# A change to a kernel

A Trainium2 kernel in raw Bass. Each change is traced through the code before it is run; then its result is given, and at the end why.

## The inputs

From the reference program:

~~~python
D_MODEL = 1024
BATCH = 1
SEQ = 512
DEPTH = 1
D_MIX = D_MODEL
HEAD_DIM = 64
D_ATTN = D_MIX // 2
N_HEADS = D_ATTN // HEAD_DIM
D_CONV = D_MIX - D_ATTN
D_IN = 3 * D_ATTN + 2 * D_CONV
CONV_WIDTH = 31
DILATED_BRANCHES = ((128, 1), (512, 4), (2048, 16))
ATTN_BLOCK = 128
N_GROUPS = 4
EXPERTS_PER_GROUP = 8
N_EXPERTS = N_GROUPS * EXPERTS_PER_GROUP
TOP_K_INNER = 2
D_EXPERT = D_MODEL // 2
MOE_BLOCK = 256
NORM_EPS = 1e-6
N_MOD = 6
CHUNK = 64
Q_BLOCK = 128
N_META = 16
SB_HEADS = 8
SB_HEAD_DIM = 64
GLA_HEADS = 4
GLA_HEAD_DK = 128
GLA_HEAD_DV = 256
GATE_RANK = 16
GATE_TAU = 16.0
D_FF = 2816
CONV_W = 3
N_BRANCHES = 2
EPS = 1e-6
SB_WIDTH = SB_HEADS * SB_HEAD_DIM
GLA_K_WIDTH = GLA_HEADS * GLA_HEAD_DK
GLA_V_WIDTH = GLA_HEADS * GLA_HEAD_DV
IN_WIDTHS = (SB_WIDTH, SB_WIDTH, SB_WIDTH, GLA_K_WIDTH, GLA_K_WIDTH, GLA_V_WIDTH, GLA_V_WIDTH, GATE_RANK, N_BRANCHES * D_MODEL)
_drawn_inputs = setup_inputs
def setup_inputs(seed=0):
    out = dict(first_inputs(seed))
    for name, value in second_inputs(seed + 1).items():
        if name != "x":
            out[name + "_2"] = value
    return out
def setup_inputs(seed=0):
    import zlib
    import numpy as np
    out = dict(_drawn_inputs(seed))
    spreads = {}
    factors = {'b_mod': 2.709,
     'g_norm1': 5.246,
     'conv_b': 8.0,
     'conv_ln_g': 7.401,
     'conv_ln_b': 7.242,
     'g_norm2': 3.135,
     'b_router_group': 8.0,
     'b_router_expert': 7.546,
     'gla_head_norm_2': 4.907,
     'norm_mix_post_2': 3.483,
     'norm_ffn_pre_2': 3.2,
     'conv_b_2': 5.098,
     'norm_ffn_post_2': 4.93}
    for name, (base, spread) in spreads.items():
        noise = np.random.default_rng([zlib.crc32(name.encode()), seed]).standard_normal(out[name].shape)
        drawn = base * np.exp(spread * noise) if base else spread * noise
        out[name] = __import__('jax').numpy.asarray(drawn.astype(out[name].dtype))
    for name, factor in factors.items():
        out[name] = (out[name] * factor).astype(out[name].dtype)
    return out
~~~

## The kernel

This version passes the check below. Parts that the changes do not touch are left out, as marked.

~~~python
import math
from contextlib import ExitStack
import concourse.bass as bass
from concourse import mybir
ALU = mybir.AluOpType
ACT = mybir.ActivationFunctionType
F32 = mybir.dt.float32
I32 = mybir.dt.int32
F32R = mybir.dt.float32r
U32 = mybir.dt.uint32
AX_X = mybir.AxisListType.X
P = 128
D = 1024
KT = D // P
SEQ = 512
TT = SEQ // P
META = 16
L2 = SEQ + META
HALF = L2 // 2
# ... lines 20 to 23 left out
HEADS, HD = 8, 64
# ... lines 25 to 31 left out
GH, DK, DV = 4, 128, 256
# ... lines 33 to 44 left out
def columns_chunk(w, c0, width=512):
# ... lines 46 to 49 left out
def build_program(nc, a, out):
    ctx = ExitStack()
    with ctx:
        fixed = 24070
        fixed_mem = ctx.enter_context(nc.sbuf_tensor("fixed", [P, fixed], F32))
        psum = ctx.enter_context(nc.psum_tensor("psum", [P, 8, 512], F32))
# ... lines 56 to 67 left out
        before = region(P)
        upto = region(P)
        future = region(P)
# ... lines 71 to 98 left out
        with nc.sbuf_tensor("first_block_memory", [P, 14576], F32) as arena:
# ... lines 100 to 119 left out
        with nc.sbuf_tensor("linear_memory", [P, 14410], F32) as arena:
# ... lines 121 to 126 left out
        g["xP"] = ctx.enter_context(nc.sbuf_tensor("mix_parts", [P, 2, KT, L2], F32R))[:, :, :, :]
        g["arena"] = ctx.enter_context(nc.sbuf_tensor("mix_memory", [P, 5960], F32))
# ... lines 129 to 132 left out
def col(g, name):
    at = 0
# ... lines 135 to 139 left out
MOD_SLOTS, COLUMN_SLOTS = 2, 4
def first_weights(g):
    w = g["a"]["w_in"][0]
    chunks, pieces = [], []
# ... lines 144 to 159 left out
class Mods:
    def __init__(self, g, arrived, column_arrived):
        at = RAW_SLOTS * RAW
# ... lines 163 to 172 left out
    def load(self, sp, c):
# ... lines 174 to 176 left out
        dst, src = columns_chunk(self.w, 512 * c)(self.slots[c % MOD_SLOTS])
# ... lines 178 to 185 left out
    step(dve.scalar_tensor_tensor(out=acc, in0=w[:, k, :], scalar=g["csil"][:, k:k + 1], in1=acc,
                                  op0=ALU.mult, op1=ALU.add))
# ... lines 188 to 200 left out
def input_projection(g):
    nc, a, psum, arena = g["nc"], g["a"], g["psum"], g["arena"]
# ... lines 203 to 235 left out
    with ExitStack() as cx:
# ... lines 237 to 245 left out
        ready, taken = sem("projection_in_psum"), sem("projection_taken")
        zeroed, dve_step, gated = sem("pads_zeroed"), sem("p1_dve_step"), sem("gated")
# ... lines 248 to 332 left out
        def _(act):
            def normed_row(k):
# ... lines 335 to 338 left out
                act.activation(hTP[:, 0, k, :], psum[:, 4 + k % 4, :], ACT.Identity, bias=modc[:, k:k + 1],
                               scale=A[:, k:k + 1]).then_inc(h_high, 1)
            def take(n):
                act.wait_ge(ready, n + 1)
                src, m = psum[:, n % 4 if n < 16 else 4 + n % 4, :], n % 4
                if n < 4:
                    act.activation(uT[:, m, TAPS - 1:TAPS - 1 + SEQ], src, ACT.Copy).then_inc(taken, 1)
                elif n < 8:
                    act.activation(y[:, m, :], src, ACT.Sigmoid).then_inc(taken, 1)
                elif n < 12:
                    act.activation(qT[:, m, :], src, ACT.Copy, scale=HD ** -0.5).then_inc(taken, 1)
                elif n < 16:
                    act.activation(kT[:, m, :], src, ACT.Copy).then_inc(taken, 1)
                else:
                    act.activation(v[:, m, :], src, ACT.Copy).then_inc(taken, 1)
            def spread_taps(s):
                steps = len(range(s, TAPS, SHIFTS))
                for c in range(P // GROUP):
                    act.activation(w4[GROUP * s:GROUP * s + GROUP, :, 0:steps, c],
                                   taps[GROUP * c:GROUP * c + GROUP, :, s::SHIFTS], ACT.Copy).then_inc(spread, 1)
            r = 0
            act.dma_start(c_rows[0:KT, :], a["c"].rearrange("a (k p) -> (a k) p", p=P)).then_inc(c_in, 16)
            for name, k in COLS:
                src = a[name].rearrange("a (k p) -> (a k) p", p=P)
                act.dma_start(rows1[r:r + k, :], src).then_inc(params, 16)
# ... lines 364 to 379 left out
            act.activation(g["cols1"], psum[:, COLS_BANK, 0:N_COLS], ACT.Copy).then_inc(cols_sb, 1)
            act.activation(bias_cols, psum[:, COLS_BANK, N_COLS:N1], ACT.Copy).then_inc(cols_sb, 1)
            act.activation(g["convw"], psum[:, COLS_BANK, N1:N1 + N2], ACT.Copy).then_inc(cols_sb, 1)
            act.activation(g["convw2"], psum[:, COLS_BANK, N1 + N2:N1 + N2 + N3], ACT.Copy).then_inc(cols_sb, 1)
# ... lines 384 to 386 left out
            act.activation(mod_rows, psum[:, MOD_BANK, :], ACT.Copy).then_inc(rows_sb, 1)
# ... lines 388 to 392 left out
            act.wait_ge(zeroed, 4)
# ... lines 394 to 399 left out
        def _(dve):
# ... lines 401 to 458 left out
            dve.wait_ge(zeroed, 2)
# ... lines 460 to 496 left out
        last = pe.transpose(g["psum"][:, 4 + k % 4, t * P:(t + 1) * P], g["xn"][:, t, k * P:(k + 1) * P], g["ident"])
    return last
def idle_products(g, pe, bank, count):
    for _ in range(count):
# ... lines 501 to 510 left out
def attention_and_conv(g):
    nc, a, psum, arena = g["nc"], g["a"], g["psum"], g["arena"]
    late, modacc = g["late"], g["modacc"]
    qT, kT, v, uT, y = g["qT"], g["kT"], g["v"], g["uT"], g["y"]
# ... lines 515 to 529 left out
    S_BANK, T_BANK, O_BANK, L_BANK, C_BANK, M_BANK = 0, 2, 4, 5, 6, 7
# ... lines 531 to 533 left out
    with ExitStack() as cx:
# ... lines 535 to 545 left out
        def _(pe):
            def scores(s):
                pair, i = divmod(s, TT)
                if s:
                    pe.wait_ge(s_sb, 2 * s)
                n = (i + 1) * P
                for r in range(2):
                    row = slice(HD * r, HD * r + HD)
                    pe.matmul(psum[:, S_BANK + r, 0:n], qT[row, pair, i * P:n], kT[row, pair, 0:n],
                              start=True, stop=True).then_inc(s_ps, 1)
# ... lines 556 to 629 left out
        def _(act):
# ... lines 631 to 636 left out
            def take_probs(s):
# ... lines 638 to 640 left out
                for r in range(2):
                    act.wait_ge(pt_ps, 2 * s + r + 1)
                    act.activation(PT[pair % 2][:, r, 0:i + 1, i * P:(i + 1) * P],
                                   psum[:, T_BANK + r, 0:(i + 1) * P].rearrange("p (j n) -> p j n", j=i + 1), ACT.Copy).then_inc(pt_sb, 1)
# ... lines 645 to 647 left out
            def mod_rows(i):
                row, half = divmod(i, 2)
                out, src = modacc[:, 2048 + 512 * i:2560 + 512 * i], psum[:, S_BANK + half, :]
                if row in (1, 2):
                    act.wait_ge(rows_ps, 2 * row + 2)
                    out = modacc[:, 2048 + D * row:2048 + D * row + D].rearrange("p (k n) -> p n k", k=KT)[:, 64 * half:64 * half + 64, :]
                    src = src.rearrange("p (n k) -> p n k", k=KT)
                else:
                    act.wait_ge(rows_ps, i + 1)
                act.activation(out, src, ACT.Copy).then_inc(rows_sb, 1)
# ... lines 658 to 678 left out
        def _(dve):
# ... lines 680 to 689 left out
            def scores(s):
                pair, i = divmod(s, TT)
                n = (i + 1) * P
                off = SEQ - n
                if s >= 3:
                    dve.wait_ge(pt_ps, 2 * s - 4)
                for r in range(2):
                    u = 2 * s + r
                    dve.wait_ge(s_ps, u + 1)
                    dve.tensor_tensor(sc[:, s % 3, r, 0:n], bias[:, (2 * pair + r) % 4, off:], psum[:, S_BANK + r, 0:n],
                                      ALU.add).then_inc(s_sb, 1)
                for r in range(2):
                    u = 2 * s + r
                    dve.wait_ge(s_sb, u + 1)
                    dve.tensor_reduce(nmax[:, u:u + 1], sc[:, s % 3, r, 0:n], AX_X, ALU.max, negate=True).then_inc(mx, 1)
# ... lines 705 to 732 left out
        def _(sp):
            zero_rows = zero_stores(g, sp)
            shift_tile(g, sp, 1)
            for n in range(2):
                dst, src = columns_chunk(a["w_out"][0], 512 * n)(g["wout"][n])
                sp.dma_start(dst, src).then_inc(g["wout_in"][n], 16)
# ... lines 739 to 741 left out
def output_and_routing(g, sem, dma_sem):
    nc, a, psum, late, dram = g["nc"], g["a"], g["psum"], g["late"], g["dram"]
# ... lines 744 to 776 left out
    both, earlier, where = tiles(EXPERTS), tiles(EXPERTS), tiles(EXPERTS)
# ... lines 778 to 785 left out
    ready, taken = sem("mix_in_psum"), sem("mix_taken")
# ... lines 787 to 797 left out
    def route_sync(sp):
# ... lines 799 to 805 left out
        for i, (sem, count) in enumerate(((ready, 2 * TT - 1), (ready, 2 * TT), (h2s, 2 * TT), (h2_low, TT), (r_ps, TT)), 2):
# ... lines 807 to 875 left out
    def route_act(act):
        act.wait_ge(vr, 1)
        act.activation(deviation, variance, ACT.Sqrt).then_inc(rt, 1)
        for m in range(CM):
            act.wait_ge(z_ok, m + 1)
            act.activation(y[:, m, :], y[:, m, :], ACT.Silu, bias=col(g, "conv_ln_b")[:, m:m + 1],
                           scale=col(g, "conv_ln_g")[:, m:m + 1]).then_inc(conv_out, 1)
        act.wait_ge(eps_ok, 1)
        for t in range(TT):
# ... lines 885 to 887 left out
            act.activation(rstd[:, t:t + 1], ss[:, t:t + 1], ACT.Sqrt, bias=eps_col, scale=1.0 / D).then_inc(root, 1)
            for half in range(2):
                act.wait_ge(t_ps, 2 * t + half + 1)
                act.activation(h2T[:, 4 * half:4 * half + 4, t * P:(t + 1) * P],
                               psum[:, 4 + half, :].rearrange("p (k n) -> p k n", k=4), ACT.Copy).then_inc(t_sb, 1)
            act.activation(h2P[:, 0, t, :], h2[:, t, :], ACT.Copy).then_inc(h2_high, 1)
# ... lines 894 to 899 left out
    def route_dve(dve, choose_rows):
        step = Steps(dve, dstep)
# ... lines 902 to 923 left out
        def choose(t):
# ... lines 925 to 928 left out
            row = logits[:, t, :]
# ... lines 930 to 958 left out
        step(dve.scalar_tensor_tensor(out=sc2.rearrange("p (k n) -> p k n", k=KT), in0=sc2.rearrange("p (k n) -> p k n", k=KT),
                                      scalar=1.0, in1=strided(g2, KT), op0=ALU.add, op1=ALU.mult))
# ... lines 961 to 989 left out
        step(dve.scalar_tensor_tensor(out=over, in0=ranks, scalar=BR - 0.5, in1=shift.unsqueeze(1).to_broadcast([P, TT, EXPERTS]),
                                      op0=ALU.is_ge, op1=ALU.mult))
# ... lines 992 to 996 left out
        step(dve.scalar_tensor_tensor(out=by_choice(place), in0=chosen.rearrange("p t k -> p k t"), scalar=float(BR),
                                      in1=by_choice(dest_at), op0=ALU.mult, op1=ALU.add))
# ... lines 999 to 1038 left out
def experts(g):
    nc, psum, dram, late, arena = g["nc"], g["psum"], g["dram"], g["late"], g["arena"]
# ... lines 1041 to 1050 left out
    BX, BG, BU, BH, BY = 0, 2, 3, 4, 5
    half = lambda h: slice(BR * h, BR * h + BR)
# ... lines 1053 to 1065 left out
    with ExitStack() as cx:
# ... lines 1067 to 1123 left out
        def _(pe):
            def select(s, u, part):
                bank = BX + u % 2
# ... lines 1127 to 1201 left out
        def _(act):
            def take_x(s, i, u):
                act.wait_ge(x_ps, s + 1)
                act.activation(xT[:, i, 2 * u:2 * u + 2, :], psum[:, BX + u % 2, :].rearrange("p (k n) -> p k n", k=2),
                               ACT.Copy).then_inc(xt_ok, 1)
# ... lines 1207 to 1289 left out
RAW_SLOTS, RAW = 3, 2048
PIECE2 = 1024
W_SLOTS = 4
class Parts:
    def __init__(self, g, chunks, pieces, arrived, high_ok, low_ok):
        self.ring = g["ring"].rearrange("p s n -> p (s n)")
        self.chunks, self.pieces, self.arrived = chunks, pieces, arrived
        self.high_ok, self.low_ok = high_ok, low_ok
        self.issued, self.done, self.weights, self.spare = 0, {}, None, None
        self.last = [max(p for p, piece in enumerate(pieces) if piece[0] == c) for c in range(len(chunks))]
    def raw(self, c):
        at = (c % RAW_SLOTS) * RAW
        return self.ring[:, at:at + RAW]
    def load_until(self, sp, n):
        while self.issued < n:
# ... lines 1305 to 1307 left out
            dst, src = self.chunks[c](self.raw(c))
            sp.dma_start(dst, src).then_inc(self.arrived[c % RAW_SLOTS], 16)
            self.issued += 1
    def slot(self, p, part):
        where = self.pieces[p][2]
        if where >= W_SLOTS:
            at = 2 * (where - W_SLOTS)
# ... lines 1315 to 1317 left out
        c, cut, _, _, shape = self.pieces[p]
# ... lines 1319 to 1329 left out
    def high(self, act, p):
        if p >= len(self.pieces):
            return
        c, _, _, before, _ = self.pieces[p]
        act.wait_ge(self.arrived[c % RAW_SLOTS], 16 * (c // RAW_SLOTS + 1))
        if before in self.done:
            sem, value = self.done[before]
            act.wait_ge(sem, value)
        raw, out = self.views(p, 0)
        act.activation(out, raw, ACT.Copy).then_inc(self.high_ok, 1)
# ... lines 1340 to 1344 left out
        _, out = self.views(p, 1)
# ... lines 1346 to 1348 left out
def columns(w, c0, width=256):
# ... lines 1350 to 1358 left out
def later_weights(g):
    a = g["a"]
    w_in, merge = a["w_in_2"][0], 4624
    chunks, pieces = [], []
    def add(chunk, *cuts):
        chunks.append(chunk)
        for cut, k, where, before in cuts:
            pieces.append((len(chunks) - 1, cut, where, before, k))
    def column_half(m):
        return lambda raw: raw.rearrange("p (k n) -> p k n", k=KT)[:, :, m * P:(m + 1) * P]
    def cut_of(k0, k, width):
        return lambda raw: raw[:, k0 * width:(k0 + k) * width].rearrange("p (k n) -> p k n", k=k)
    def ring(n):
        return n % W_SLOTS, n - W_SLOTS
    def two(chunk, cuts, k):
        n = len(pieces)
        add(chunk, *[(cut, k) + ring(n + i) for i, cut in enumerate(cuts)])
# ... lines 1376 to 1382 left out
    n = len(pieces)
# ... lines 1384 to 1399 left out
    assert len(pieces) == WO_AT
# ... lines 1401 to 1406 left out
    assert len(pieces) == UP_AT
    for j in range(FM // 2):
# ... lines 1409 to 1411 left out
        for i in range(2):
            for c in (up, gate):
                n = len(pieces)
                before = n - 4 if n >= UP_AT + 4 else WO_AT + 2 + n - UP_AT
                pieces.append((c, column_half(i), n % W_SLOTS, before, KT))
    assert len(pieces) == DOWN_AT
    for i in range(FM // 2):
        two(block_of_rows(a["w_ffn_down_2"][0], 2 * P * i, 2, 0, D), [cut_of(0, 1, D), cut_of(1, 1, D)], 1)
    return chunks, pieces
Q_AT, K_AT, V_AT, GQ_AT, LR_AT, GK_AT, GV_AT, GR_AT = 0, 4, 8, 12, 16, 17, 21, 29
MGLA_AT, MSB_AT, GOUT_AT, SBO_AT, WO_AT, UP_AT = 37, 45, 53, 61, 65, 73
# ... lines 1423 to 1427 left out
def turned(pe, out, w, x, lo, width, k_tiles=KT, m0=0):
    for k in range(k_tiles):
        last = three(pe, out, lambda part: w(part)[:, k, m0:m0 + P], lambda part: x(part)[:, k, lo:lo + width],
                     k == 0, k == k_tiles - 1)
    return last
def token_columns(t):
    return slice(META + t * P, META + (t + 1) * P) if t < TT else slice(0, P)
def combine(g, sem, dma_sem):
    a, psum, rows_memory, dram = g["a"], g["psum"], g["rows_memory"], g["dram"]
# ... lines 1437 to 1468 left out
    def finish_dve(dve):
        step = Steps(dve, dstep)
# ... lines 1471 to 1482 left out
        def pre_norm(t):
            i, n = t + 1, P if t >= 0 else META
            src = res[:, t, :] if t >= 0 else meta
# ... lines 1486 to 1489 left out
            dve.scalar_tensor_tensor(out=hn[0:n, i % 2, :], in0=src[0:n, :], scalar=rstd2[0:n, i:i + 1], in1=gpre[0:n, :],
                                     op0=ALU.mult, op1=ALU.mult).then_inc(hn_ok, 1)
        def low_rows(i):
            for half in range(2):
                dve.wait_ge(hn_high, 2 * i + half + 1)
                out, src = place(1, i, half)
                high, _ = place(0, i, half)
                dve.tensor_tensor(out, src, high.bitcast(F32), ALU.subtract).then_inc(hn_low, 1)
        for p in range(Q_AT, K_AT):
# ... lines 1499 to 1510 left out
    def finish_act(act):
        def squares_of(src, out, n, done, count):
            if squared[0]:
                act.wait_ge(*squared[0])
            act.activation(squares[0:n, :], src, ACT.Square, accum_out=out).then_inc(done, 1)
            squared[0] = (done, count)
        squared = [None]
        def first_half(t):
# ... lines 1519 to 1521 left out
            act.activation(rstd[:, t:t + 1], ss[:, t:t + 1], ACT.Sqrt, bias=eps_col, scale=1.0 / D).then_inc(root, 1)
        def second_half(t):
# ... lines 1524 to 1528 left out
            act.activation(rstd2[0:n, i:i + 1], ss2[0:n, i:i + 1], ACT.Sqrt, bias=eps_col[0:n, :], scale=1.0 / D).then_inc(root2, 1)
        def take(i):
            for half in range(2):
                act.wait_ge(hn_ps, 2 * i + half + 1)
                out, src = place(0, i, half)
                act.activation(out, src, ACT.Copy).then_inc(hn_high, 1)
        def weigh(t):
            act.wait_ge(y_in[t], 32)
            y0 = y[:, 2 * t, :]
            act.activation(y0, y0, ACT.Copy, scale=weight[:, 2 * t:2 * t + 1]).then_inc(weighted, 1)
        for p in range(Q_AT, K_AT):
# ... lines 1540 to 1553 left out
    def finish_pe(pe):
        def project(m):
            w = parts.use(pe, Q_AT + m)
            turned(pe, psum[:, 4 + m, 0:HALF], w, lambda part: hnP[:, part], 0, HALF)
# ... lines 1558 to 1566 left out
                last.then_inc(hn_ps, 1)
            if i >= 3:
                pe.wait_ge(hn_low, 6)
                project(2 * (i - 3))
                project(2 * (i - 3) + 1)
    return finish_sync, finish_pool, finish_pe, finish_act, finish_dve
HISTORY = 2
UP_PARTS = ((META - HISTORY, 256 + HISTORY), (META + 256, 256))
# ... lines 1575 to 1598 stand in the diff
        ready, taken, zeroed = sem("sb_projection_in_psum"), sem("sb_projection_taken"), sem("sb_pads_set")
        z_ps, z_sb, soft, sp_ok, dstep = sem("z_in_psum"), sem("z_ready"), sem("log_term_ready"), sem("softplus_ready"), sem("sb_dve_step")
        astep = sem("sb_act_step")
        q_ps, q_sb = sem("linear_queries_in_psum"), sem("linear_queries_taken")
        r_ps, arg_ok, w_ok, pv_ps, pv_sb = sem("rest_in_psum"), sem("exponent_ready"), sem("stick_weights_ready"), sem("sb_out_in_psum"), sem("sb_out_ready")
        block = cx.enter_context(nc.Block())
# ... lines 1605 to 1613 stand in the diff
        def _(pe):
            for n in range(EARLY):
                pe.nop().then_inc(ready, 1)
            def project(n):
# ... lines 1618 to 1630 stand in the diff
                    for k in range(4):
                        last = three(pe, psum[:, BANKS[n % 4], 0:256], lambda part: hnP[:, part, 4 * j + k, cols],
                                     lambda part: w(part)[:, k, :], j + k == 0, j == 1 and k == 3)
                last.then_inc(ready, 1)
                if t == TT:
                    parts.read_by(V_AT + 2 * c, ready, n + 1)
                    parts.read_by(V_AT + 2 * c + 1, ready, n + 1)
            for n in range(EARLY, len(outputs)):
                project(n)
            def linear_query(h):
# ... lines 1641 to 1664 stand in the diff
                for n, i in enumerate((3, 2, 1, 0, "x", "m")):
                    before = {0: 6 * h - 1, 1: 6 * h - 2, 2: 6 * h + 1, 3: 6 * h + 2, 4: 6 * h + 3, 5: 6 * h}[n]
# ... lines 1667 to 1672 stand in the diff
                        last = pe.matmul(psum[0:META, 3, :], ones[:, 0:META], tail[:, Z_AT[0]:Z_AT[0] + 512], start=False, stop=True)
                    else:
                        w = (TT - i) * P
                        o = psum[:, 3 + n % 2, 0:w]
                        last = pe.matmul(o, upto, s[:, Z_AT[i]:Z_AT[i] + w], start=True, stop=(i == 3))
                        if i < 3:
                            later_keys = s if i == 2 else tail
                            last = pe.matmul(o[:, P:], ones, later_keys[:, Z_AT[i + 1]:Z_AT[i + 1] + w - P], start=False, stop=True)
                    last.then_inc(r_ps, 1)
            def values(h):
# ... lines 1683 to 1721 stand in the diff
            def take_rows(r):
                c, t = row_outputs[r]
# ... lines 1724 to 1730 stand in the diff
                take_projection(n)
            step = Steps(act, astep)
            def log_term(h):
                act.wait_ge(z_sb, 6 * h + 6)
                if h >= 2:
                    act.wait_ge(pv_ps, 2 * (h - 1))
                z, w = zbuf[:, h % 2, :], wbuf[:, h % 2, :]
                step(act.activation(w, z, ACT.Abs))
                step(act.activation(w, w, ACT.Exp, scale=-1.0))
                act.activation(w, w, ACT.Ln, bias=1.0).then_inc(soft, 1)
            def take(h):
                lo = 64 * (h % 2)
                act.wait_ge(pv_ps, 2 * h + 1)
# ... lines 1744 to 1750 stand in the diff
            log_term(1)
            for r in range(2, TT + 1):
                take_rows(r)
            parts.high(act, GQ_AT)
            take_rows(TT + 1)
            parts.high(act, GQ_AT + 1)
            for r in range(TT + 2, 2 * (TT + 1)):
                take_rows(r)
            parts.high(act, GQ_AT + 2)
            parts.high(act, GQ_AT + 3)
            for h in range(HEADS):
# ... lines 1762 to 1764 left out
                act.activation(gq[:, h // 2, (h % 2) * HALF:(h % 2 + 1) * HALF], psum[:, 7, 0:HALF], ACT.Copy,
                               scale=DK ** -0.5).then_inc(q_sb, 1)
                take(h)
                if h % 2:
                    parts.high(act, GQ_AT + h // 2 + W_SLOTS)
                if h + 2 < HEADS:
                    log_term(h + 2)
        @block.vector
        def _(dve):
# ... lines 1774 to 1795 stand in the diff
                step(dve.scalar_tensor_tensor(out=s, in0=z, scalar=0.0, in1=w, op0=ALU.max, op1=ALU.add))
                for i in (2, 1, 0):
                    o, later_keys = Z_AT[i], (s if i == 2 else w)
                    step(dve.tensor_copy(w[:, o:o + P], s[:, o:o + P]))
                    step(dve.tensor_tensor(w[:, o + P:o + (TT - i) * P], s[:, o + P:o + (TT - i) * P],
                                           later_keys[:, Z_AT[i + 1]:Z_AT[i + 1] + (TT - i - 1) * P], ALU.add))
                dve.engine_nop().then_inc(sp_ok, 1)
            def exponents(h):
                z = zbuf[:, h % 2, :]
                for n, i in enumerate((3, 2, 1, 0, "x", "m")):
                    dve.wait_ge(r_ps, 6 * h + n + 1)
                    if i == "m":
                        p, r = z[0:META, Z_META:Z_META + META], psum[0:META, 2, META:2 * META]
                    elif i == "x":
                        p, r = z[0:META, Z_META + META:], psum[0:META, 3, :]
                    else:
# ... lines 1812 to 1820 stand in the diff
            for h in range(HEADS):
                exponents(h)
                if h < 2:
                    parts.low(dve, GQ_AT + 2 + h)
                elif h % 2 == 0:
                    parts.low(dve, GQ_AT + h // 2 - 1 + W_SLOTS)
# ... lines 1827 to 1833 stand in the diff
            parts.load_until(sp, 13)
    parts.new_phase()
def gated_linear(g):
    nc, a, psum, arena, big, small = g["nc"], g["a"], g["psum"], g["arena"], g["big"], g["small"]
    parts, hnP, ones, ident = g["parts"], g["hnP"], g["ones"], g["ident"]
    GW = GH * L2
    flat = lambda x: x.rearrange("p h n -> p (h n)")
# ... lines 1841 to 1843 left out
    qe, ke = heads(big[:, 0:GW]), heads(big[:, GW:2 * GW])
    g["oT"] = oT = big[:, 0:2 * GW].rearrange("p (k n) -> p k n", k=KT)
    g["gr"] = gr = big[:, 3 * GW:3 * GW + (TT + 1) * HALF].rearrange("p (i n) -> p i n", i=TT + 1)
# ... lines 1847 to 1857 left out
    wup, lrT = late[0:16, 0:512], late[0:16, 512:512 + L2]
# ... lines 1859 to 1870 left out
    BANKS = [0, 1, 2]
# ... lines 1872 to 1883 left out
    with ExitStack() as cx:
        sem, dma_sem = g["semaphores"](cx)
        ready, taken, small_in = sem("gla_projection_in_psum"), sem("gla_projection_taken"), dma_sem("gate_weights_loaded")
# ... lines 1887 to 1906 left out
        def _(pe):
            def bank(n):
                if n >= len(BANKS):
                    pe.wait_ge(taken, n - len(BANKS) + 1)
                return psum[:, BANKS[n % len(BANKS)], :]
            w = parts.use(pe, LR_AT)
            for i in range(2):
                turned(pe, bank(LR + i)[:, 0:HALF], w, x, i * HALF, HALF).then_inc(ready, 1)
# ... lines 1915 to 1917 left out
            for h in range(GH):
                for i in range(2):
                    pe.matmul(bank(LR + 2 + 2 * h + i)[:, 0:HALF], wup[:, h * P:(h + 1) * P], lrT[:, i * HALF:(i + 1) * HALF],
                              start=True, stop=True).then_inc(ready, 1)
            for h in range(GH):
                w = parts.use(pe, GK_AT + h)
                for i in range(2):
                    turned(pe, bank(GK + 2 * h + i)[:, 0:HALF], w, x, i * HALF, HALF).then_inc(ready, 1)
# ... lines 1926 to 1941 left out
            def value_rows(r):
                c, t = row_outputs[r]
                out = bank(ROWS + r)[:, 0:256]
# ... lines 1945 to 1964 left out
            for c, (c0, n) in enumerate(span):
# ... lines 1966 to 1990 left out
                lo, width = UP_PARTS[c % 2]
                turned(pe, psum[:, 7, 0:width], w, x, lo, width).then_inc(gr_ps, 1)
# ... lines 1993 to 2003 left out
        def _(act):
            step = Steps(act, astep)
            def take(n, dst, rows_, width, scale=1.0, func=ACT.Copy, bias=None):
                act.wait_ge(ready, n + 1)
                kw = {} if bias is None else {"bias": bias}
                act.activation(dst, psum[0:rows_, BANKS[n % 3], 0:width], func, scale=scale, **kw).then_inc(taken, 1)
            half = lambda x, h, i: x[:, h, i * HALF:(i + 1) * HALF]
            for i in range(2):
                take(LR + i, lrT[:, i * HALF:(i + 1) * HALF], 16, HALF)
            parts.high(act, LR_AT + W_SLOTS)
            act.wait_ge(nb_ok, 1)
            for h in range(GH):
                for i in range(2):
                    take(LR + 2 + 2 * h + i, half(qe, h, i), P, HALF, scale=-1.0, func=ACT.Identity, bias=nbias[:, h:h + 1])
# ... lines 2018 to 2020 left out
            step(act.activation(flat(e), flat(e), ACT.Exp, scale=-1.0))
            act.activation(flat(e), flat(e), ACT.Ln, bias=1.0).then_inc(soft, 1)
            for h in range(GH):
                for i in range(2):
                    take(GK + 2 * h + i, half(k, h, i), P, HALF)
# ... lines 2026 to 2033 left out
            for n in range(LEVELS):
                act.wait_ge(diff, n + 1)
                act.activation(level_part(e, n), level_part(e, n), ACT.Exp, scale=1.0 / 16).then_inc(e_ok, 1)
# ... lines 2037 to 2039 left out
            act.activation(flat(e), flat(cs), ACT.Exp, scale=-1.0 / 16).then_inc(qd_e, 1)
# ... lines 2041 to 2047 left out
            def take_oT(c):
                c0, n = span[c]
                for i in range(2):
                    act.wait_ge(oT_ps, 2 * c + i + 1)
                    act.activation(oT[:, 4 * i:4 * i + 4, c0:c0 + n],
                                   psum[:, 5 + i, :].rearrange("p (k n) -> p k n", k=4)[:, :, 0:n], ACT.Copy).then_inc(oT_ok, 1)
            for c, (c0, n) in enumerate(span):
                act.wait_ge(kd_ps, c + 1)
                act.activation(kd[0:n, c % 2, :], psum[0:n, 0, :], ACT.Copy).then_inc(kd_sb, 1)
# ... lines 2057 to 2065 left out
                width = UP_PARTS[c % 2][1]
                act.activation(gr[:, c, 0:width], psum[:, 7, 0:width], ACT.Copy).then_inc(gr_sb, 1)
# ... lines 2068 to 2079 left out
                step(dve.scalar_tensor_tensor(out=masks[:, l, :], in0=xor, scalar=1.0, in1=g["before"], op0=ALU.is_equal,
                                              op1=ALU.mult))
# ... lines 2082 to 2178 left out
        _, n = self.rows(t)
        for i, bank in enumerate(banks):
# ... lines 2181 to 2194 left out
        for i, bank in enumerate(banks):
            c = slice(512 * i, 512 * i + 512)
            step(dve.scalar_tensor_tensor(out=tmp[0:n, c], in0=self.g["psum"][0:n, bank, :], scalar=rstd, in1=gain[0:n, c],
                                          op0=ALU.mult, op1=ALU.mult))
        dve.tensor_tensor(rows, rows, tmp[0:n, 0:D], ALU.add).then_inc(self.added, 1)
FFN_BANKS = (2, 0, 3, 1, 4, 5)
WO_ORDER = [(j, n) for n in range(2) for j in range(4)]
WO_FIRST = [(0, 0), (1, 0), (2, 0), (0, 1), (3, 0), (1, 1), (2, 1), (3, 1)]
def mix_and_project(g):
    nc, a, psum, arena, big, small = g["nc"], g["a"], g["psum"], g["arena"], g["big"], g["small"]
    parts, hnP, xP, ident, sbT, oT = g["parts"], g["hnP"], g["xP"], g["ident"], g["sbT"], g["oT"]
# ... lines 2206 to 2215 left out
    BANKS = [0, 1, 2, 3]
# ... lines 2217 to 2219 left out
    half = lambda x, n: x[:, n // 2, UP_PARTS[n % 2][0]:sum(UP_PARTS[n % 2])]
    bank = lambda n: psum[:, BANKS[n % 4], 0:UP_PARTS[n % 2][1]]
    gate_of = lambda n: tmp[:, n % 2, 0:UP_PARTS[n % 2][1]]
    with ExitStack() as cx:
        sem, dma_sem = g["semaphores"](cx)
        loads = dma_sem("mix_gain_loaded")
        ready, gate_ok, taken = sem("mixing_in_psum"), sem("gate_ready"), sem("mixing_taken")
# ... lines 2227 to 2243 left out
        def _(pe):
            def output(n, first, group, x, k_tiles=KT, tiles=1):
# ... lines 2246 to 2248 left out
                before = n - len(BANKS)
                if before >= GOUT:
                    pe.wait_ge(taken, before - GOUT + 1)
                elif before >= EARLY:
                    pe.wait_ge(gate_ok, before + 1)
                turned(pe, bank(n), w, x, *UP_PARTS[i], k_tiles, (m % tiles) * P).then_inc(ready, 1)
# ... lines 2255 to 2299 left out
            lo, width = UP_PARTS[0]
# ... lines 2301 to 2304 left out
        def _(act):
            def gate(n, dst, func):
                if n >= EARLY:
                    act.wait_ge(ready, produced(n))
                act.activation(dst, g["gr"][:, n, 0:UP_PARTS[n % 2][1]] if n < EARLY else bank(n), func).then_inc(gate_ok, 1)
            def high_output(n):
                act.wait_ge(gated, n + 1)
                act.activation(half(xP[:, 0], n), half(oT, n), ACT.Copy).then_inc(o_high, 1)
# ... lines 2313 to 2330 left out
            for k in range(4):
                act.activation(sbP[:, 0, k, :], sbT[:, k, :], ACT.Copy).then_inc(sb_high, 1)
# ... lines 2333 to 2336 left out
            for n in range(16):
                act.wait_ge(mixed, n + 1)
                act.activation(half(xP[:, 0], n), half(sg_gla, n), ACT.Copy).then_inc(m_high, 1)
# ... lines 2340 to 2353 left out
            def take(t):
                for h in range(2):
                    act.wait_ge(hn_ps, 2 * t + h + 1)
                    out, src = place(0, t, h)
                    act.activation(out, src, ACT.Copy).then_inc(hn_high, 1)
# ... lines 2359 to 2374 left out
        def _(dve):
# ... lines 2376 to 2390 left out
            for k in range(4):
                dve.wait_ge(sb_high, k + 1)
                dve.tensor_tensor(sbP[:, 1, k, :], sbT[:, k, :], sbP[:, 0, k, :].bitcast(F32), ALU.subtract).then_inc(sb_low, 1)
            for n in range(16):
                dve.wait_ge(gate_ok, GLA + n + 1)
                dve.wait_ge(ready, produced(GOUT + n))
                dve.tensor_tensor(half(sg_gla, n), half(sg_gla, n), bank(GOUT + n), ALU.mult).then_inc(taken, 1)
# ... lines 2398 to 2404 left out
            for n in range(16):
                dve.wait_ge(gate_ok, SBG + n + 1)
                dve.wait_ge(ready, produced(SBO + n))
                dve.tensor_tensor(half(sg_sb, n), half(sg_sb, n), bank(SBO + n), ALU.mult).then_inc(taken, 1)
# ... lines 2409 to 2429 left out
            def low_rows(t):
                for h in range(2):
                    dve.wait_ge(hn_high, 2 * t + h + 1)
                    out, src = place(1, t, h)
                    high, _ = place(0, t, h)
                    dve.tensor_tensor(out, src, high.bitcast(F32), ALU.subtract).then_inc(hn_low, 1)
# ... lines 2436 to 2454 left out
def feed_forward(g):
    nc, a, psum, arena, big, small = g["nc"], g["a"], g["psum"], g["arena"], g["big"], g["small"]
# ... lines 2457 to 2467 left out
    BANKS = FFN_BANKS
    convw = lambda j, m: g["convw2"][:, j * FM + m:j * FM + m + 1]
    with ExitStack() as cx:
        sem, dma_sem = g["semaphores"](cx)
        loads, stored = dma_sem("ffn_gain_loaded"), dma_sem("output_stored")
        ready, taken, dstep = sem("ffn_in_psum"), sem("ffn_taken"), sem("ffn_dve_step")
# ... lines 2474 to 2479 left out
        def _(pe):
            def bank(n):
# ... lines 2482 to 2487 left out
            for m in range(FM):
                w = parts.use(pe, UP_AT + 2 * m)
                for i, (lo, width) in enumerate(UP_PARTS):
# ... lines 2491 to 2493 left out
                    else:
                        turned(pe, bank(n)[:, 0:width], w, tokens, lo, width).then_inc(ready, 1)
# ... lines 2496 to 2498 left out
                turned(pe, bank(3 * m + 2)[:, c], w, tokens, META + c.start, SEQ - c.start).then_inc(ready, 1)
# ... lines 2500 to 2519 left out
        def high_product(act, m):
            if m < FM:
# ... lines 2522 to 2524 left out
                act.activation(prodP[:, m % AHEAD, 0, :], products[m], ACT.Copy).then_inc(prod_high, 1)
# ... lines 2526 to 2531 left out
        def _(act):
            for m in range(FM):
                if m >= 2:
                    act.wait_ge(conv_ok, m - 1)
                at = 0
                for i, (_, width) in enumerate(UP_PARTS):
                    act.wait_ge(ready, 3 * m + i + 1)
                    act.activation(up[:, m % 2, at:at + width], psum[:, BANKS[(3 * m + i) % 6], 0:width], ACT.Copy).then_inc(taken, 1)
# ... lines 2540 to 2558 left out
        def _(dve):
            step = Steps(dve, dstep)
            def conv(m):
                dve.wait_ge(taken, 2 * m + 2)
                src, dst = up[:, m % 2, :], y[:, m % 2, :]
# ... lines 2564 to 2569 left out
            def product(m):
                dve.wait_ge(act_ok, m + 1)
                dve.wait_ge(ready, 3 * m + 3)
                dve.tensor_tensor(products[m], y[:, m % 2, :], psum[:, BANKS[(3 * m + 2) % 6], :], ALU.mult).then_inc(prod_ok, 1)
# ... lines 2574 to 2620 left out
~~~

## The check

Each version is built for the chip and then run in the instruction-level simulator with its race detector on. The run must end, and the outputs must be finite and agree with the reference within bounds. A version can fail by a data race, a semaphore race, a deadlock, NaN or inf, wrong values, a read of memory that it has not written, or a refusal by the build. The simulator fills memory that was never written with NaN and refuses most reads of bytes that still belong to an earlier tile.

## Change 1, to the kernel above

~~~diff
--- before.py
+++ after.py
@@ -1575,24 +1575,29 @@
 Z_AT = {3: 0, 2: 128, 1: 384, 0: 768}
 Z_META = 1280
 Z_ALL = Z_META + L2
+K_ROWS, LATER_KEYS = META + 2 * P, META + 2 * P
 def stick_breaking(g):
     nc, a, psum, arena, big = g["nc"], g["a"], g["psum"], g["arena"], g["big"]
     parts, hnP, ones, upto, future = g["parts"], g["hnP"], g["ones"], g["upto"], g["future"]
     sbuf = big[:, 0:2 * Z_ALL].rearrange("p (i n) -> p i n", i=2)
     g["sbT"] = sbT = big[:, 8 * L2:12 * L2].rearrange("p (m n) -> p m n", m=4)
-    qT = sbT
     g["gq"] = gq = big[:, 7656:7656 + 4 * L2].rearrange("p (h n) -> p h n", h=GH)
-    kz = arena[:, 0:8 * L2].rearrange("p (h n) -> p h n", h=HEADS)
+    q2 = arena[:, 0:8 * L2].rearrange("p (h n) -> p h n", h=HEADS)
     o = 8 * L2
     v = arena[:, o:o + 2560].rearrange("p (t n) -> p t n", t=TT + 1)
     o += 2560
     wbuf = arena[:, o:o + 2 * Z_ALL].rearrange("p (i n) -> p i n", i=2)
     o += 2 * Z_ALL
     zbuf = arena[:, o:o + 2 * Z_ALL].rearrange("p (i n) -> p i n", i=2)
+    o += 2 * Z_ALL
+    k2 = [src[:, at:at + K_ROWS] for src, at in [(big, 6336 + K_ROWS * n) for n in range(4)] +
+          [(big, 2 * Z_ALL), (big, 2 * Z_ALL + K_ROWS), (big, 9768), (arena, o)]]
     x = lambda part: hnP[:, part]
     BANKS = [4, 5, 6, 7]
     EARLY = 4
     outputs = [(Q_AT, m, i) for i in range(2) for m in range(4)] + [(K_AT, m, i) for m in range(4) for i in range(2)]
+    columns_of = lambda first, i: ((0, HALF), (HALF, HALF))[i] if first == Q_AT else ((0, LATER_KEYS), (LATER_KEYS, 2 * P))[i]
+    PIECES = (("0", 0, 0), ("x", 1, 1), ("1", 0, 0), ("2", 1, 1), ("3", 1, 7), ("m", 1, 2))
     row_outputs = [(c, t) for c in range(2) for t in range(TT + 1)]
     with ExitStack() as cx:
         sem, dma_sem = g["semaphores"](cx)
@@ -1605,9 +1610,6 @@
         @block.gpsimd
         def _(pool):
             step = Steps(pool, zeroed)
-            for h in range(HEADS):
-                lo = 64 * (1 - h % 2)
-                step(pool.memset(kz[lo:lo + 64, h, :], 0.0))
             step(pool.memset(v[:, TT, :], 0.0))
             step(pool.memset(zbuf[:, :, Z_META:], NEG))
         @block.tensor
@@ -1618,13 +1620,16 @@
                 first, m, i = outputs[n]
                 w = parts.use(pe, first + m)
                 pe.wait_ge(taken, n - 3)
-                turned(pe, psum[:, BANKS[n % 4], 0:HALF], w, x, i * HALF, HALF).then_inc(ready, 1)
+                lo, width = columns_of(first, i)
+                turned(pe, psum[:, BANKS[n % 4], 0:width], w, x, lo, width).then_inc(ready, 1)
                 if i == 1:
                     parts.read_by(first + m, ready, n + 1)
             def project_rows(r):
                 c, t = row_outputs[r]
                 n = len(outputs) + r
                 pe.wait_ge(taken, n - 3)
+                if r == 3:
+                    pe.wait_ge(z_sb, 11)
                 cols = token_columns(t)
                 for j in range(2):
                     w = parts.use(pe, V_AT + 2 * c + j)
@@ -1641,24 +1646,28 @@
                 w = parts.use(pe, GQ_AT + h // 2)
                 if h:
                     pe.wait_ge(q_sb, h)
+                pe.wait_ge(z_sb, 6 * min(h + 1, HEADS - 1) + 5)
                 turned(pe, psum[:, 7, 0:HALF], w, x, (h % 2) * HALF, HALF).then_inc(q_ps, 1)
                 if h % 2:
                     parts.read_by(GQ_AT + h // 2, q_ps, h + 1)
-            def scores(h):
-                q = qT[:, h // 2, :]
-                for n, i in enumerate((3, 2, 1, 0, "x", "m")):
-                    c = 6 * h + n
-                    if c >= 2:
-                        before = {0: 6 * h - 1, 1: 6 * h - 2, 2: c - 1, 3: c - 1, 4: c - 1, 5: 6 * h}[n]
-                        if before > 0:
-                            pe.wait_ge(z_sb, before)
+            def scores(h, pieces):
+                for n in pieces:
+                    i, r, bank = PIECES[n]
+                    row = slice(HD * r, HD * r + HD)
+                    before = {0: 6 * h - 2, 2: 6 * h + 2, 4: 6 * h - 1, 5: 6 * h}.get(n, 0)
+                    if before > 0:
+                        pe.wait_ge(z_sb, before)
+                    if i == "3" and h >= 2:
+                        pe.wait_ge(q_sb, h - 1)
                     if i == "m":
-                        pe.matmul(psum[0:META, 2, 0:META], kz[:, h, 0:META], q[:, 0:META], start=True, stop=True).then_inc(z_ps, 1)
+                        out, k, q = psum[0:META, bank, 0:META], k2[h][row, 0:META], q2[row, h, 0:META]
                     elif i == "x":
-                        pe.matmul(psum[0:META, 0, :], kz[:, h, 0:META], q[:, META:], start=True, stop=True).then_inc(z_ps, 1)
+                        out, k, q = psum[0:META, bank, :], k2[h][row, 0:META], q2[row, h, META:]
                     else:
-                        lo = META + i * P
-                        pe.matmul(psum[:, n % 2, 0:L2 - lo], kz[:, h, lo:lo + P], q[:, lo:], start=True, stop=True).then_inc(z_ps, 1)
+                        t = int(i)
+                        lo, at = META + t * P, (0, P, META, META + P)[t]
+                        out, k, q = psum[:, bank, 0:L2 - lo], k2[h][row, at:at + P], q2[row, h, lo:]
+                    pe.matmul(out, k, q, start=True, stop=True).then_inc(z_ps, 1)
             def rest(h):
                 s, tail = sbuf[:, h % 2, :], wbuf[:, h % 2, :]
                 pe.wait_ge(sp_ok, h + 1)
@@ -1667,6 +1676,7 @@
                     if before > 0:
                         pe.wait_ge(arg_ok, before)
                     if i == "m":
+                        pe.wait_ge(z_sb, 6 * min(h + 2, HEADS))
                         last = pe.matmul(psum[0:META, 2, META:2 * META], upto[:, 0:META], s[:, Z_META:Z_META + META], start=True, stop=True)
                     elif i == "x":
                         pe.matmul(psum[0:META, 3, :], upto[:, 0:META], s[:, Z_META + META:], start=True, stop=False)
@@ -1683,39 +1693,48 @@
                 w = wbuf[:, h % 2, :]
                 pe.wait_ge(w_ok, h + 1)
                 if h:
-                    pe.wait_ge(pv_sb, 2 * h)
+                    pe.wait_ge(pv_sb, 3 * h)
                 hc = slice(h * HD, (h + 1) * HD)
-                pe.matmul(psum[0:HD, 5, :], v[:, TT, hc], w[:, Z_META + META:], start=True, stop=False)
-                for i in range(TT):
-                    last = pe.matmul(psum[0:HD, 5, i * P:], v[:, i, hc], w[:, Z_AT[i]:Z_AT[i] + (TT - i) * P],
-                                     start=False, stop=(i == TT - 1))
+                first, second = psum[0:HD, 5, :], psum[HD:2 * HD, 5, :]
+                for out, i in ((first, "x"), (second, 1), (first, 0), (second, 2), (second, 3)):
+                    if i == "x":
+                        pe.matmul(out, v[:, TT, hc], w[:, Z_META + META:], start=True, stop=False)
+                    else:
+                        last = pe.matmul(out[:, i * P:], v[:, i, hc], w[:, Z_AT[i]:Z_AT[i] + (TT - i) * P], start=(i == 1), stop=(i in (0, 3)))
                 last.then_inc(pv_ps, 1)
                 pe.matmul(psum[0:HD, 6, 0:META], v[:, TT, hc], w[:, Z_META:Z_META + META], start=True, stop=True).then_inc(pv_ps, 1)
-            pe.wait_ge(zeroed, HEADS + 1)
+            pe.wait_ge(zeroed, 1)
             pe.wait_ge(taken, 16)
-            scores(0)
-            scores(1)
+            scores(0, range(6))
+            scores(1, range(6))
             for r in range(len(row_outputs)):
                 project_rows(r)
             pe.wait_ge(taken, len(outputs) + len(row_outputs))
             for h in range(HEADS):
                 rest(h)
                 linear_query(h)
+                if h + 2 < HEADS:
+                    scores(h + 2, (0, 1))
                 values(h)
                 if h + 2 < HEADS:
-                    scores(h + 2)
+                    scores(h + 2, (2, 3, 4, 5))
         @block.scalar
         def _(act):
             def take_projection(n):
                 first, m, half = outputs[n]
                 act.wait_ge(ready, n + 1)
-                src = psum[:, BANKS[n % 4], 0:HALF]
-                i = slice(half * HALF, (half + 1) * HALF)
-                if first == Q_AT:
-                    last = act.activation(qT[:, m, i], src, ACT.Copy, scale=HD ** -0.5)
-                else:
-                    act.activation(kz[0:64, 2 * m, i], src[0:64, :], ACT.Copy)
-                    last = act.activation(kz[64:128, 2 * m + 1, i], src[64:128, :], ACT.Copy)
+                bank = psum[:, BANKS[n % 4], :]
+                lo, width = columns_of(first, half)
+                for r in range(2):
+                    src, h = bank[HD * r:HD * r + HD, :], 2 * m + r
+                    if first == Q_AT:
+                        for d in range(2):
+                            last = act.activation(q2[HD * d:HD * d + HD, h, lo:lo + width], src[:, 0:width], ACT.Copy, scale=HD ** -0.5)
+                    elif half == 0:
+                        act.activation(k2[h][HD:, 0:META], src[:, 0:META], ACT.Copy)
+                        last = act.activation(k2[h][0:HD, 0:2 * P], src[:, META:LATER_KEYS], ACT.Copy)
+                    else:
+                        last = act.activation(k2[h][HD:, META:], src[:, 0:2 * P], ACT.Copy)
                 last.then_inc(taken, 1)
                 if half == 1:
                     parts.high(act, first + m + W_SLOTS)
@@ -1724,7 +1743,7 @@
                 n = len(outputs) + r
                 act.wait_ge(ready, n + 1)
                 if t == TT:
-                    act.wait_ge(zeroed, HEADS + 1)
+                    act.wait_ge(zeroed, 1)
                 rows = P if t < TT else META
                 act.activation(v[0:rows, t, c * 256:(c + 1) * 256], psum[0:rows, BANKS[n % 4], 0:256], ACT.Copy).then_inc(taken, 1)
             for n in range(len(outputs)):
@@ -1744,7 +1763,7 @@
                 act.activation(sbT[lo:lo + 64, h // 2, META:], psum[0:HD, 5, :], ACT.Copy).then_inc(pv_sb, 1)
                 act.wait_ge(pv_ps, 2 * h + 2)
                 act.activation(sbT[lo:lo + 64, h // 2, 0:META], psum[0:HD, 6, 0:META], ACT.Copy).then_inc(pv_sb, 1)
-            act.wait_ge(zeroed, HEADS + 2)
+            act.wait_ge(zeroed, 2)
             log_term(0)
             take_rows(0)
             take_rows(1)
@@ -1774,22 +1793,30 @@
             step = Steps(dve, dstep)
             for p in range(K_AT, GQ_AT):
                 parts.low(dve, p)
-            def take_scores(h):
+            def take_scores(h, pieces):
                 z = zbuf[:, h % 2, :]
                 if h >= 2:
                     dve.wait_ge(w_ok, h - 1)
-                for n, i in enumerate((3, 2, 1, 0, "x", "m")):
+                for n in pieces:
+                    i, _, bank = PIECES[n]
                     dve.wait_ge(z_ps, 6 * h + n + 1)
                     if i == "m":
-                        last = dve.tensor_tensor(z[0:META, Z_META:Z_META + META], psum[0:META, 2, 0:META], future[0:META, 0:META], ALU.add)
+                        last = dve.tensor_tensor(z[0:META, Z_META:Z_META + META], psum[0:META, bank, 0:META], future[0:META, 0:META], ALU.add)
                     elif i == "x":
-                        last = dve.tensor_copy(z[0:META, Z_META + META:], psum[0:META, 0, :])
+                        last = dve.tensor_copy(z[0:META, Z_META + META:], psum[0:META, bank, :])
                     else:
-                        w, o = (TT - i) * P, Z_AT[i]
-                        if i < 3:
-                            dve.tensor_copy(z[:, o + P:o + w], psum[:, n % 2, P:w])
-                        last = dve.tensor_tensor(z[:, o:o + P], psum[:, n % 2, 0:P], future, ALU.add)
+                        t = int(i)
+                        w, o, src = (TT - t) * P, Z_AT[t], psum[:, bank, :]
+                        if t < 3:
+                            dve.tensor_copy(z[:, o + P:o + w], src[:, P:w])
+                        last = dve.tensor_tensor(z[:, o:o + P], src[:, 0:P], future, ALU.add)
                     last.then_inc(z_sb, 1)
+            def add_later_keys(h):
+                lo = 64 * (h % 2)
+                dve.wait_ge(pv_ps, 2 * h + 1)
+                dve.wait_ge(pv_sb, 3 * h + 1)
+                out = sbT[lo:lo + 64, h // 2, META + P:]
+                dve.tensor_tensor(out, out, psum[HD:2 * HD, 5, P:], ALU.add).then_inc(pv_sb, 1)
             def softplus(h):
                 z, w, s = zbuf[:, h % 2, :], wbuf[:, h % 2, :], sbuf[:, h % 2, :]
                 dve.wait_ge(soft, h + 1)
@@ -1812,9 +1839,9 @@
                         w = (TT - i) * P
                         p, r = z[:, Z_AT[i]:Z_AT[i] + w], psum[:, 3 + n % 2, 0:w]
                     dve.tensor_tensor(p, p, r, ALU.subtract).then_inc(arg_ok, 1)
-            dve.wait_ge(zeroed, HEADS + 2)
-            take_scores(0)
-            take_scores(1)
+            dve.wait_ge(zeroed, 2)
+            take_scores(0, range(6))
+            take_scores(1, range(6))
             softplus(0)
             parts.low(dve, GQ_AT)
             parts.low(dve, GQ_AT + 1)
@@ -1827,7 +1854,10 @@
                 if h + 1 < HEADS:
                     softplus(h + 1)
                 if h + 2 < HEADS:
-                    take_scores(h + 2)
+                    take_scores(h + 2, (0, 1))
+                add_later_keys(h)
+                if h + 2 < HEADS:
+                    take_scores(h + 2, (2, 3, 4, 5))
             parts.low(dve, GK_AT + 2)
         @block.sync
         def _(sp):
~~~

### Trace

1. The hunks in order.
 - Setup: `qT`/`kz` give way to `q2` (arena 0:4224) and eight `k2` strips of 272 columns in `big` and `arena`; `columns_of` and `PIECES` are new.
 - Pool: the `kz` memsets go, so `zeroed` ends at 2.
 - PE projection: K is cut into widths 272/256; `project_rows(3)` gains a `z_sb` wait.
 - `linear_query`: gains a `z_sb` wait (bank 7).
 - `scores`: K=64 row tiles, banks 0, 1, 7, 2.
 - `rest` "m": gains a `z_sb` wait (bank 2).
 - `values`: two 64-partition halves of bank 5, `pv_sb` counted by 3.
 - PE loop: scores split around `values`.
 - ACT: `take_projection` copies changed, `zeroed` counts changed.
 - DVE: `take_scores` takes pieces; `add_later_keys` is new.

2. Space and overlap. Z_ALL = 1280+528 = 1808, so `sbuf` is big 0:3616. The strips at `2 * Z_ALL` run 3616:4160, below `sbT` at 4224:6336. Four strips run 6336:7424, below `gq` at 7656:9768. One strip is 9768:10040. The last is at arena o = 4224+2560+3616+3616 = 14016, ending at 14288 of the 14410 in `linear_memory`. All strips are disjoint from the live views printed. The length of `big` is set in left-out lines, so the strip ending at 10040 cannot be confirmed; nothing printed contradicts it.

3. Are all key and query bytes written before use? For Q, each r and d writes `q2[HD*d.., h, lo..]` for (0,264) and (264,264), so both row halves hold all 528 columns. For K, half 0 gives rows 64: columns 0:16 (meta) and rows 0:64 columns 0:256 (tokens 0–255). Half 1 gives rows 64: columns 16:272 (tokens 256–511). Reads are "0" at 0:128 and "1" at 128:256 in row 0; "2" at 16:144 and "3" at 144:272 in row 1; "x" and "m" at 0:16 in row 1. The unwritten corner, rows 0:64 columns 256:272, is never read. The zeros in `kz` are not needed because contraction is now over 64 rows. The first four outputs, already in banks 4–7 from `combine`, are Q with i=0 and width HALF, and still match.

4. The `zeroed` count: step 1 is `v`, step 2 is `zbuf`. Waits of 1 on PE and ACT before `v` and of 2 before `zbuf` match. No wait of HEADS+1 remains in the printed hunks.

5. Score banks on first trips. Head 0: n0→bank 0, n1→bank 1, n2 waits `z_sb` 2 (n0 and n1 taken), which also frees bank 1 for n3. n4 goes to bank 7: `taken` ≥ 16 has freed output 15. n5 goes to bank 2. Head 1: n0 waits 4 (n2, n3 of head 0 taken), n2 waits 8, n4 waits 5 (the earlier "3"), n5 waits 6. Each equals the DVE count in PIECES order. Row tiles per bank: bank 0 always row 0, bank 1 always row 1, so no two row tiles write one bank concurrently there. That is the case the Trainium skill's PSUM page warns of for TensorE pairs.

6. Bank 7 has other users. `project_rows(3)` has n=19 and uses BANKS[3]=7; it waits `z_sb` 11, which is head 1's n4. `linear_query(h)` waits 6*min(h+1,7)+5: 11 at h=0, 29 at h=3, 47 at h=7, each being head h+1's "3" (head 7's own at the end). `scores(h+2)` n4 waits `q_sb` h+1, so the ACT read of the query is done. Closed in both directions.

7. Bank 2. `rest(h)` "m" waits 6*min(h+2,8): 12, …, 48, so head h+1's "m" has been read. The reverse: `scores(h+2)` "m" rewrites bank 2 while DVE might still read rest(h)'s "m"? It is issued after `values(h)`, which waits `w_ok` h+1. The increment of `w_ok` lies in left-out lines; the weights it announces come from exponents counted by `arg_ok`, and the old order also put that score after `values`.

8. `values`. The first half runs x (start, 512 columns) then i=0 (stop, 512 columns) on quadrants 0–1. The second runs i=1 (start, columns 128:), then 2, then 3 (stop) on quadrants 2–3. Does interleaving two starts in one bank erase a partial sum? The PSUM page of the Trainium skill says clearing covers only the quadrants written, and groups in different quadrants are independent. Both use all 128 rows, so only column tiles differ. `last` is the i=3 product, the final one issued; the TensorE page has matmuls complete in order, so `pv_ps` covers both halves. Columns 0:128 of the second half are never written, and the DVE reads only `P:`.

9. `pv_sb` now has two incrementing engines. Per head: ACT from bank 5, ACT from bank 6, DVE add. `values(h)` waits 3h, needing all three of every earlier head; only then can `pv_ps` reach 2h+1 and ACT give 3h+1. Could the DVE wait of 3h+1 be met by another increment? ACT's second copy follows the first on a strict FIFO queue, and the DVE's own comes later. So 3h+1 means bank 5 has been copied. The second ACT and the DVE increment are unordered, but no printed wait asks for 3h+2.

10. `add_later_keys` operands: SBUF out/in0 `sbT[lo:lo+64, h//2, 144:]`, 384 columns, and PSUM 64:128 columns 128:512, also 384. One SBUF and one PSUM input, so the two-SBUF quadrant rule does not apply. ACT's concurrent meta copy writes columns 0:16 only. ACT has finished with bank 5 and PE waits 3(h+1) before rewriting it. x and 0 plus 1, 2, 3 is the old sum.

11. Deadlock in the new order, trip h. PE: rest(h), query(h), scores(h+2) n0–n1, values(h), n2–n5. DVE: exponents(h), softplus(h+1), take n0–n1, add(h), take n2–n5. ACT: weights(h), query copy, take(h), log_term(h+2). n2 waits `z_sb` 6(h+2)+2, from takes placed before add(h). add(h) needs values(h), whose `pv_sb` 3h came from trip h-1, and take(h), which precedes log_term. log_term(h+2) needs 6(h+2)+6, after add(h). softplus(h+1) needs log_term(h+1) from trip h-1. At start, DVE lows 4–11 need highs issued by `take_projection` before scores, so row 3's wait of 11 is reached. Trips 6 and 7 skip scores but still add; `z_sb` ends at 48 and `pv_sb` at 24. No cycle.

12. Weighing. No fault follows from the printed lines. The riskiest access is the DVE add reading the upper half of bank 5; `dve.wait_ge(pv_sb, 3 * h + 1)` and `pe.wait_ge(pv_sb, 3 * h)` close it. Residual doubt rests on the unseen length and tenants of `big` past 9768. The forecast is a pass.

Verdict before the run: it passes the check (chance of passing: 77 in 100).

### Result

The version passed the check. It also gave the right result on a Trainium2 chip.

## Why change 1 passed

A near version failed with a data race:

~~~text
PsumBankConflict: PSUM bank conflict (core 0): DVE READ(psum) and the earlier PE WRITE(psum) both use PSUM bank 2, partitions 0-31, and nothing orders them: the earlier instruction is PE instruction #3609 and engine DVE is only synchronized with PE instructions through #3608.
Prior Instruction I-7357 :  PE Matmult out=[dt.float32@psum_set+1024:[[4096, 16], [1, 16]]] in=[dt.float32@linear_memory_set+922240:[[14410, 64], [1, 16]], dt.float32@fixed_set+1552960:[[24070, 64], [1, 16]]] start_tensor_calc=True stop_tensor_calc=True tile_size=(64, 32) tile_position=(64, 0)  update:S[z_in_psum]++1
[cut]
~~~

From that version to this one (the hunks that bear on the fault; one other is left out):

~~~diff
--- before.py
+++ after.py
@@ -1598,5 +1598,5 @@
     outputs = [(Q_AT, m, i) for i in range(2) for m in range(4)] + [(K_AT, m, i) for m in range(4) for i in range(2)]
     columns_of = lambda first, i: ((0, HALF), (HALF, HALF))[i] if first == Q_AT else ((0, LATER_KEYS), (LATER_KEYS, 2 * P))[i]
-    PIECES = (("0", 0, 0), ("x", 1, 1), ("1", 0, 0), ("2", 1, 1), ("3", 1, 2), ("m", 1, 2))
+    PIECES = (("0", 0, 0), ("x", 1, 1), ("1", 0, 0), ("2", 1, 1), ("3", 1, 7), ("m", 1, 2))
     row_outputs = [(c, t) for c in range(2) for t in range(TT + 1)]
     with ExitStack() as cx:
@@ -1629,4 +1629,6 @@
                 n = len(outputs) + r
                 pe.wait_ge(taken, n - 3)
+                if r == 3:
+                    pe.wait_ge(z_sb, 11)
                 cols = token_columns(t)
                 for j in range(2):
@@ -1645,4 +1647,5 @@
                 if h:
                     pe.wait_ge(q_sb, h)
+                pe.wait_ge(z_sb, 6 * min(h + 1, HEADS - 1) + 5)
                 turned(pe, psum[:, 7, 0:HALF], w, x, (h % 2) * HALF, HALF).then_inc(q_ps, 1)
                 if h % 2:
@@ -1652,7 +1655,9 @@
                     i, r, bank = PIECES[n]
                     row = slice(HD * r, HD * r + HD)
-                    before = {0: 6 * h - 2, 2: 6 * h + 2, 4: 6 * h}.get(n, 0)
+                    before = {0: 6 * h - 2, 2: 6 * h + 2, 4: 6 * h - 1, 5: 6 * h}.get(n, 0)
                     if before > 0:
                         pe.wait_ge(z_sb, before)
+                    if i == "3" and h >= 2:
+                        pe.wait_ge(q_sb, h - 1)
                     if i == "m":
                         out, k, q = psum[0:META, bank, 0:META], k2[h][row, 0:META], q2[row, h, 0:META]
@@ -1662,5 +1667,5 @@
                         t = int(i)
                         lo, at = META + t * P, (0, P, META, META + P)[t]
-                        out, k, q = psum[:, bank, S3_AT if t == 3 else 0:][:, 0:L2 - lo], k2[h][row, at:at + P], q2[row, h, lo:]
+                        out, k, q = psum[:, bank, 0:L2 - lo], k2[h][row, at:at + P], q2[row, h, lo:]
                     pe.matmul(out, k, q, start=True, stop=True).then_inc(z_ps, 1)
             def rest(h):
@@ -1802,5 +1807,5 @@
                     else:
                         t = int(i)
-                        w, o, src = (TT - t) * P, Z_AT[t], psum[:, bank, S3_AT if t == 3 else 0:]
+                        w, o, src = (TT - t) * P, Z_AT[t], psum[:, bank, :]
                         if t < 3:
                             dve.tensor_copy(z[:, o + P:o + w], src[:, P:w])
~~~

The easiest break is a DVE read of one score piece while PE writes the next piece into the same bank. The near version's `PIECES` put both "3" and "m" in bank 2. Its message prints an output at `psum_set+1024`, 16 by 16, which is column 0 of bank 2: the "m" product, PE #3609. DVE was synchronized only through #3608, likely "3", so the read was likely the "3" add. Starting "3" at `S3_AT`, whose value is not printed, was evidently meant to keep the columns apart, but a conflict is counted per bank, for partitions 0-31. That rule is in the message, and the Trainium skill's PSUM page says the same and adds that disjoint columns do not help; the near version on a chip is not run.

`("3", 1, 7)` now leaves "m" as the only score piece in bank 2. Bank 7's other writers are ordered by `pe.wait_ge(z_sb, 11)` before row output 3 and by `pe.wait_ge(z_sb, 6 * min(h + 1, HEADS - 1) + 5)` before each query. The other way, `pe.wait_ge(q_sb, h - 1)` holds "3" until the query is copied out. In bank 2, "m" waits `5: 6 * h`, and `rest` waits `6 * min(h + 2, HEADS)`.

The trace in hindsight. The forecast was right. Step 6 decided it, with the counts 11, 29 and 47 correct, and step 7 covered bank 2; step 12 nevertheless ranked bank 5 as riskiest. Step 8, "Columns 0:128 of the second half are never written", is true of `values`, which that step is about; the earlier projections had written bank 5 on all 128 partitions, and no printed read depends on that.

Step 7 rested its reverse order on left-out `w_ok` lines. A printed line closes it: piece 2 of head h+2 waits `z_sb` 6h+14, and DVE reaches that count only after `exponents(h)`. Step 11's ACT order rests partly on left-out lines too. The pass settles for the simulator that the strip in `big` ending at column 10040 fits and that no cycle exists.

To carry over. When score pieces are moved between PSUM banks, check every DVE read against the next PE write to that bank, even at disjoint columns, and then list the new bank's other users and the wait in each direction.
